# A change to a kernel

A Trainium2 kernel in raw Bass. Each change is traced through the code before it is run; then its result is given, and at the end why.

## The inputs

From the reference program:

~~~python
D_MODEL = 1024
BATCH = 1
SEQ = 128
DEPTH = 2
DEC_BATCH = 1
DEC_SEQ = 256
PAST_LEN = 128
GRID_W = 64
N_MIXERS = 2
N_HYENA_LAYERS = (DEPTH + 1) // 2
N_ATTN_LAYERS = DEPTH // 2
SHORT_CONV = 3
FILTER_HIDDEN = 64
N_BANDS = 16
POS_EMB_DIM = 1 + 2 * N_BANDS
DECAY_TARGET = 1e-2
FAST_DECAY_PCT = 0.3
SLOW_DECAY_PCT = 1.5
N_HEADS = 16
HEAD_DIM = D_MODEL // N_HEADS
WIN_ROWS = 8
WIN_COLS = 16
Q_BLOCK = 128
N_GROUPS = 4
EXPERTS_PER_GROUP = 4
N_EXPERTS = N_GROUPS * EXPERTS_PER_GROUP
TOP_K = 2
D_EXPERT = 512
DEEPNORM_ALPHA = (2 * DEPTH) ** 0.25
DEEPNORM_BETA = (8 * DEPTH) ** -0.25
LN_EPS = 1e-5
kernel_name = 'hybrid_hyena_natten_hmoe_diffusion_step'
~~~

The reference program's inputs, by name, type and shape:

~~~text
x_prompt: float32 [1, 128, 1024]
x_sample: float32 [1, 256, 1024]
cache_k: float32 [1, 1, 16, 128, 64]
cache_v: float32 [1, 1, 16, 128, 64]
c: float32 [1, 1024]
c_ctx: float32 [1024]
w_ada: float32 [2, 1024, 6144]
b_ada: float32 [2, 6144]
ln_g: float32 [2, 2, 1024]
ln_b: float32 [2, 2, 1024]
hy_w_in: float32 [1, 1024, 3072]
hy_b_in: float32 [1, 3072]
hy_conv_w: float32 [1, 3, 3072]
hy_conv_b: float32 [1, 3072]
hy_f_w1: float32 [1, 33, 64]
hy_f_b1: float32 [1, 64]
hy_f_w2: float32 [1, 64, 64]
hy_f_b2: float32 [1, 64]
hy_f_w3: float32 [1, 64, 2048]
hy_f_freq: float32 [1, 64]
hy_decay: float32 [1, 2048]
hy_d: float32 [1, 1024]
hy_w_out: float32 [1, 1024, 1024]
hy_b_out: float32 [1, 1024]
na_w_qkv: float32 [1, 1024, 3072]
na_b_qkv: float32 [1, 3072]
na_rpb: float32 [1, 16, 15, 31]
na_w_out: float32 [1, 1024, 1024]
na_b_out: float32 [1, 1024]
moe_w_group: float32 [2, 1024, 4]
moe_b_group: float32 [2, 4]
moe_w_expert: float32 [2, 1024, 16]
moe_b_expert: float32 [2, 16]
moe_w_up: float32 [2, 16, 1024, 1024]
moe_w_down: float32 [2, 16, 512, 1024]
~~~

## The kernel

This version passes the check below. Parts that the changes do not touch are left out, as marked.

~~~python
import itertools
import math
from contextlib import ExitStack
import numpy as np
import concourse.bass as bass
from concourse import mybir
D = 1024
KT = D // 128
PROMPT, SAMPLE = 128, 256
TOK = PROMPT + SAMPLE
TT = TOK // 128
COND = [0, 1, 1]
# ... lines 13 to 15 left out
GRID_W, ROWS, WIN_ROWS, WIN_COLS = 64, SAMPLE // 64, 8, 16
# ... lines 17 to 28 left out
TOKENS_AT = [slice(1, 1 + PROMPT), *(slice(PROMPT + 2 + k, PROMPT + 2 + k + 255, 2) for k in range(2))]
# ... lines 30 to 34 left out
COND_SEG = [("cond0", 0, 0), ("cond1", 0, 1), ("cond2", 0, 2), ("cond3", 0, 3), ("cond4", 0, 11),
# ... lines 36 to 38 left out
LOAD_ORDER = ["cond0", "cond1", "cond2", "cond3", "in_0", "sb0", "dot0_4", "in_1", "dot0_5", "dot0_6", "in_2", "dot0_7", "in_3", "dot0_8",
# ... lines 40 to 42 left out
LAST_DOTS = [f"dot{l}_{DOTS[l][-1]}" for l in range(DEPTH)]
PIECES = {"out0": OUT_W, "out1": OUT_W, "moe0": MOE_W, "moe1": MOE_W}
W_AT, W_SLOT, W_COUNT, W_PREV = {}, [], [], []
def place_weights():
    free, held, last, loads = list(range(RING)), [], {}, {}
    for name in LOAD_ORDER:
# ... lines 49 to 55 left out
        else:
            slots = []
            for _ in range(n):
# ... lines 59 to 67 left out
            last[slot] = len(W_SLOT) - 1
place_weights()
def ending(l):
    return [(f"out{l}_00", 1), (f"out{l}_01", 1), (f"out{l}_10", 1), (f"xf{l}_0", 2), (f"out{l}_11", 1), (f"logit{l}_0", 1), (f"tok{l}_0", 2),
            (f"out{l}_20", 1), (f"xf{l}_1", 2), (f"out{l}_21", 1), (f"logit{l}_1", 1), (f"tok{l}_1", 2),
# ... lines 73 to 79 stand in the diff
                    if s < 5],
                  ("cond9", 1), ("in_5", 4), ("cond9_sum", 1), ("cond4", 1),
                  ("ut", 6), ("cond4_sum", 1), ("cond5", 1), *[(f"dft{n}", 2) for n in range(6)], ("cond5_sum", 1),
                  ("cond6", 1), ("gm0", 4), ("cond6_sum", 1), ("inv", 8), *ending(0),
                  ("cond7", 1), ("cond8", 1), ("cond7_sum", 1), ("cond8_sum", 1), ("xm1_2", 2), ("xm1_0", 2), ("v_02", 1), ("xm1_1", 2), ("v_00", 1), ("v_01", 1),
                  ("qk", 16), ("v_10", 1), ("v_11", 1), ("v_12", 1), ("kctx", 2), ("gm1a", 2), ("gm1b", 2), *ending(1)]:
    G_AT[_name] = _at
    _at += _n
# ... lines 88 to 92 left out
def bank_of(g):
    if g in APART:
        return APART[g]
    if SIDE_AT <= g < SIDE_END:
        return SIDE_BANKS[(g - SIDE_AT) % 3]
    shift = 0
    for first, fixed, bank in (("out0_00", "xf0_2", 4), ("qk", "qk", 6), ("out1_00", "xf1_2", 4)):
        if g >= G_AT[first]:
            shift = bank - G_AT[fixed] % 8
    return (g + shift) % 8
# ... lines 103 to 105 left out
V_COLS = 312
# ... lines 107 to 109 left out
MC_TRI, MC_ONES, MC_PREF = 0, 128, 256
# ... lines 111 to 120 left out
def shape_constants():
# ... lines 122 to 130 left out
    cp, sp = tables(PROMPT)
# ... lines 132 to 134 left out
    for L in (PROMPT, SAMPLE):
        pos = np.arange(L, dtype=np.float32)[by_parity if L == SAMPLE else slice(None), None]
# ... lines 137 to 147 left out
    moe[:, MC_TRI:MC_TRI + 128] = np.triu(np.ones((128, 128)), 1)
# ... lines 149 to 156 left out
def side_by_side(A, feat, cols):
    vectors = np.concatenate([A[n].reshape(-1, 128) for n in ("b_ada", "c_ctx", "c")]
                             + [A["na_b_qkv"][0, 0:2 * D].reshape(-1, 128)]
# ... lines 160 to 175 left out
def laid_out(A):
    def by_columns(w):
        return np.stack([in_pieces(w[:, at_:at_ + 512], 8)[0] for at_ in range(0, w.shape[1], 512)])
    return {"k_seg": np.stack([in_pieces(A["w_ada"][l][:, 512 * n:512 * n + 512], 8)[0] for _, l, n in COND_SEG]),
# ... lines 180 to 182 left out
def neighbour_bias(rpb):
# ... lines 184 to 186 left out
    row = np.arange(ROWS)
    dr = row[None] - row[:, None] + WIN_ROWS - 1
# ... lines 189 to 194 left out
def build(nc, A, y_prompt, y_sample, new_k, new_v):
# ... lines 196 to 200 left out
    with ctx:
        origin = (nc.sbuf_base + 31) // 32 * 32
        def at(name, shape, offset, dt=f32):
            return nc.alloc_sbuf_tensor_at(name, shape, dt, offset=origin + offset)
# ... lines 205 to 207 left out
        RK = RTOK + 12288
        RM = RK + 24576
        RS = RM + 15872
        ring = [at(f"ring{r}", [128, 4096], r * 16384) for r in range(RING)]
        ring += [at("ring6", [128, 4096], RA), at("ring7", [128, 4096], RA + 16384), at("ring8", [128, 4096], RK + 8192),
                 at("ring9", [128, 4096], RA + 32768), at("ring10", [128, 4096], RS)]
# ... lines 214 to 216 left out
        hsum = at("hsum", [128, 3, D], RA)
        hdif = at("hdif", [128, 3, D], RA + 12288)
# ... lines 219 to 224 left out
        Y = at("Y", [128, 3, 2, D], RA)
        kT = at("kT", [128, KT, TOK], RA + 12288)
        pos_all = at("pos_all", [128, 2, TOK], RK)
        oh_tok = at("oh_tok", [128, 2, TT, SLOT_TOK], RK + 3072)
# ... lines 229 to 235 stand in the diff
        fw3 = at("fw3", [128, D], RTOK)
        ftmp = [at("ftmp0", [128, 2, 512], RTOK + 8192), at("ftmp1", [128, 2, 512], RM + 10240)]
        zt = at("zt", [128, 2, PAD + 1], RM + 10240)
        acc = at("acc", [128, PAD + 1], RM + 10240 + 2 * (PAD + 1) * 4)
# ... lines 240 to 249 left out
        decay = at("decay", [128, 3, 2 * D], RK)
        K = at("K", [128, 3, 2, D], RK)
        rows = at("rows", [128, 2, D], RK)
        row_beta = at("row_beta", [128, D], RA + 12288)
        rows_moe = at("rows_moe", [128, 3, D], RK + 8192)
        PT = at("PT", [128, 2, 2, 384], RK)
        bm = at("bm", [128, 3, 2, 384], RK + 6144)
        vctx = at("vctx", [128, D], RK + 15360)
# ... lines 258 to 262 left out
        kst = at("kst", [128, D], RK + 20480)
# ... lines 264 to 308 left out
        arow_at = [at("arow0", [128, 2, 512], RS + 12288 + 4096), at("arow1", [128, 2, 512], RS + 12288)]
        ytmp = [at("tmp", [128, 2, 512], RM + 10240), at("ytmp1", [128, 2, 512], RS + 12288 + 4096)]
        tmp = ytmp[0]
        o = RS
        x = at("x", [128, TT, D], o); o += 12288
        gate = at("gate", [128, 2, D], o)
        gate_s = at("gate_s", [128, 2, 256], o + 4096)
        bv = at("bv", [128, D], o + 4096)
        slot_gate = at("slot_gate", [128, 256], o + 6144)
        ohT = at("ohT", [128, TT, 128], o + 7168, b16)
        skip = at("skip", [128, D], o); o += 8192
        first = at("first", [128, V_COLS + 136], o); o += 4 * V_COLS + 544
        VT, ident, cols = first[:, 0:V_COLS], first[:, V_COLS:V_COLS + 128], first[:, V_COLS + 128:V_COLS + 136]
# ... lines 322 to 331 left out
        ps = [ctx.enter_context(nc.psum_tensor(f"bank{i}", [128, 512], f32)) for i in range(8)]
# ... lines 333 to 335 left out
        group_ready = sem("group_ready")
        evacuated = [sem(f"evacuated{b}") for b in range(8)]
        first_in, x_in, filt_in, rows_in, rows_moe_in, moe_in, att_in, dft_in, skip_in, skip_ready = (
            sem(n) for n in ("first_in", "x_in", "filt_in", "rows_in", "rows_moe_in", "moe_in", "att_in", "dft_in", "skip_in", "skip_ready"))
# ... lines 340 to 342 left out
        ones_ready, in0_half, row_ready = sem("ones_ready"), sem("in0_half"), sem("row_ready")
# ... lines 344 to 347 left out
        mlp_in, dabs_in, hdif_ready = sem("mlp_in"), sem("dabs_in"), sem("hdif_ready")
# ... lines 349 to 393 left out
        def wait_group(eng, g):
            eng.wait_ge(group_ready, g + 1)
        def wait_evacuated(eng, g):
            eng.wait_ge(evacuated[g % 8], g // 8 + 1)
# ... lines 398 to 401 left out
        def _(sp):
# ... lines 403 to 427 left out
            def wait_slot_free(i):
# ... lines 429 to 431 left out
                for l in range(DEPTH):
# ... lines 433 to 439 left out
                    for r, n in enumerate(DOTS[l]):
                        if j == W_AT[f"dot{l}_{n}"]:
                            sp.wait_ge(dot_done, rows_by_dve(l, r))
                            return
                sp.wait_ge(group_ready, last_group(j) + 1)
# ... lines 445 to 454 left out
            def experts(l):
# ... lines 456 to 460 left out
                for i in range(MOE_W):
# ... lines 462 to 468 left out
                    if e < FIRST:
                        who = slice(e, e + 1)
                    elif c == 0:
                        who = bass.ds(sp.value_load(NBi[0:1, NB_ID + e:NB_ID + e + 1], min_val=0, max_val=EXPERTS - 1), 1)
# ... lines 473 to 482 left out
                    elif slot == RING + 1 or slot == RING + 2:
                        sp.wait_ge(group_ready, G_AT[f"out{l}_21"] + 1)
                        if l == 1:
                            sp.wait_ge(kv_out, 32)
                    elif slot == RING:
                        sp.wait_ge(group_ready, G_AT[f"tok{l}_2"] + 2)
# ... lines 489 to 498 left out
            def rows_after_experts(l):
                piece_used(l, max(i for i in range(MOE_W) if W_SLOT[W_AT[f"moe{l}"] + i] == RING + 2))
                for src, r in ((A["ln_g"][l, 1], 1), (A["ln_b"][l, 1], 2)):
                    sp.dma_start(rows_moe[:, r, :], bass.AP(src.tensor, src.offset, [[0, 128], [1, D]])).then_inc(rows_moe_in, 16)
# ... lines 503 to 505 left out
            def load_named(name):
                kind, _, n = name.partition("_")
                if name.startswith("cond"):
                    cond(int(name[4:]))
                elif name == "in_0":
                    i = W_AT[name]
                    wait_slot_free(i)
                    for b, landed in enumerate((in0_half, w_loaded[W_SLOT[i]])):
                        half = slice(2048 * b, 2048 * b + 2048)
# ... lines 515 to 521 left out
                    load(W_AT[name], A[f"k_ada{l}"][int(n) - DOTS[l][0]])
                else:
                    i = W_AT[name]
                    wait_slot_free(i)
                    sp.dma_start(ring[W_SLOT[i]][:, 0:2 * D], bass.AP(A["k_cond"].tensor, A["k_cond"].offset, [[0, 128], [1, 2 * D]])
# ... lines 527 to 533 stand in the diff
            cond(1)
            cond(2)
            cond(3)
            sp.dma_start(x[:, 0, :], A["x_prompt"][0]).then_inc(x_in, 16)
            sp.dma_start(x[:, 1:3, :], A["x_sample"][0].rearrange("(t p) d -> p t d", p=128)).then_inc(x_in, 16)
            for name in LOAD_ORDER[LOAD_ORDER.index("in_0"):LOAD_ORDER.index("out0")]:
                load_named(name)
                if name == "in_0":
                    sp.dma_start(dft[:], A["k_dft"]).then_inc(dft_in, 16)
                    sp.wait_ge(group_ready, G_AT["decay3"] + 1)
                    sp.dma_start(skip[0:1, :], bass.AP(A["hy_d"].tensor, A["hy_d"].offset, [[D, 1], [1, D]])).then_inc(skip_in, 16)
            for s in range(OUT_W):
                load(W_AT["out0"] + s, A["k_out"][0, s])
            experts(0)
            for name in LOAD_ORDER[LOAD_ORDER.index("cond7"):LOAD_ORDER.index("out1")]:
                if name == "qkv_0":
                    rows_after_experts(0)
                load_named(name)
# ... lines 552 to 555 left out
            for h in range(2):
                hs = slice(h * 512, (h + 1) * 512)
                sp.wait_ge(tile2_done, h + 1)
                sp.dma_start(y_sample[0, 128:256, hs], x[:, 2, hs]).then_inc(y_out, 16)
            for h in range(2):
                hs = slice(h * 512, (h + 1) * 512)
                sp.wait_ge(ln_done, 3 * TT + 1 + h)
                sp.dma_start(y_prompt[0, :, hs], x[:, 0, hs]).then_inc(y_out, 16)
            for h in range(2):
                hs = slice(h * 512, (h + 1) * 512)
# ... lines 566 to 569 left out
        def _(pool):
            def row_to_all(dst, src, n):
                return pool.dma_start(dst, bass.AP(src.tensor, src.offset, [[0, 128], [1, n]]))
# ... lines 573 to 584 left out
            def mirrored(r):
                hs = slice(0, 512)
# ... lines 587 to 591 left out
            for n in range(5):
                h, q = divmod(n, 3)
                hs = slice(h * 512, (h + 1) * 512)
# ... lines 595 to 601 left out
            def load_rows(l, bias):
                row_to_all(rows[:, 0, :], bias, D).then_inc(bv_in, 16)
                row_to_all(rows[:, 1, :], A["ln_g"][l, 0], D).then_inc(rows_in, 16)
            def load_beta(l):
                row_to_all(row_beta[:], A["ln_b"][l, 0], D).then_inc(rows_in, 16)
            def moe_side(l):
# ... lines 608 to 618 left out
                for t in range(TT):
                    for h in range(2):
                        wait_evacuated(pool, G_AT[f"tok{l}_{t}"] + h)
# ... lines 622 to 641 left out
                def load_group(n, column, b):
# ... lines 643 to 645 left out
                    nc.gpsimd.indirect_dma_start(
                        out=group_row[b][:, :], out_offset=None, in_=token_rows[l][:, :],
                        in_offset=bass.IndirectOffsetOnAxis(ap=rows_now[b][:, :], axis=0)).then_inc(S[f"rows{b}_in"], 16)
                pool.wait_ge(S["rows_stored"], 48)
                pool.wait_ge(S["list_ready"], 1)
                load_group(1, slice(1, 2), 1)
                load_group(2, slice(2, 3), 0)
                pool.wait_ge(nb_ready, l + 1)
                pool.wait_ge(evacuated[G_AT[f"gf{l}"] % 8], G_AT[f"gf{l}"] // 8 + 1)
                total = pool.value_load(NBi[0:1, NB_ALL:NB_ALL + 1], min_val=EXPERTS, max_val=MAX_BLOCKS)
                with pool.Fori(0, total >> 1) as i:
                    for b in range(2):
                        pool.wait_ge(S["xgT_ready"], i * 2 + b + 2)
                        load_group(i * 2 + b + 3, bass.ds(i * 2 + b + 3, 1), 1 - b)
            pool.wait_ge(group_ready, G_AT["inv"] + KT)
# ... lines 661 to 664 left out
            row_to_all(bv[:], A["na_b_qkv"][:, 2 * D:3 * D], D).then_inc(bv_in, 16)
# ... lines 666 to 682 left out
            for h in range(2):
                hs = slice(h * 512, (h + 1) * 512)
# ... lines 685 to 689 left out
        def _(pe):
            def bank(g):
                if g >= 8:
                    wait_evacuated(pe, g - 8)
                if SIDE_AT + 3 <= g < SIDE_END:
                    wait_evacuated(pe, g - 3)
                elif SIDE_AT <= g < SIDE_END:
                    for before in range(SIDE_AT - 8, SIDE_AT):
                        if bank_of(before) == bank_of(g):
                            wait_evacuated(pe, before)
# ... lines 700 to 705 stand in the diff
                out = bank(G_AT[name])
                wait_weights(pe, i)
                w = w_view(i, 8, 512)
                for j in range(KT):
                    q = slice(32 * (j % 4), 32 * (j % 4) + 32)
                    last = mm(out[q, :], scond[:, j, :], w[:, j, :], j < 4, j >= 4)
                last.then_inc(group_ready, 1)
            def cond_sum_of(k):
                name, l, n0 = COND_SEG[k]
                out = bank(G_AT[f"{name}_sum"])
                wait_evacuated(pe, G_AT[name])
                for f in range(4):
                    last = mm(out[:, 2 * f:2 * f + 2], arow_at[l][:, n0 % 2, f * 128:(f + 1) * 128], cond_sum[:])
                last.then_inc(group_ready, 1)
            def gates(name, l, first_col, conds=(0, 1)):
                for c in conds:
                    for h in range(2):
                        g = G_AT[name] + 2 * (c - conds[0]) + h
                        out = bank(g)
                        for j in range(4):
                            col = mod[l][:, first_col + 4 * h + j, c:c + 1]
                            last = mm(out[:, j * 128:(j + 1) * 128], col.to_broadcast([128, 128]), ident[:])
                        last.then_inc(group_ready, 1)
            def transpose_tiles(name, src, count):
                for j in range(count):
                    out = bank(G_AT[name] + j)
                    for t in range(TT):
                        last = nc.tensor.transpose(out[:, t * 128:(t + 1) * 128], src[:, t, j * 128:(j + 1) * 128], ident[:])
                    last.then_inc(group_ready, 1)
            def turn_tile(name, src, t):
                for h in range(2):
                    out = bank(G_AT[name] + h)
                    for j in range(4):
                        last = nc.tensor.transpose(out[:, j * 128:(j + 1) * 128], src(4 * h + j, t), ident[:])
                    last.then_inc(group_ready, 1)
            def x_block(j, t):
                return x[:, t, j * 128:(j + 1) * 128]
            def to_tokens(name, src):
                for t in range(TT):
                    for h in range(2):
                        out = bank(G_AT[name] + 2 * t + h)
# ... lines 747 to 770 stand in the diff
            cond_rows_of(0)
            pe.wait_ge(mh_ready, 2)
            pe.wait_ge(filt_in, 32)
            for t in range(TT):
                filter_taps(t)
# ... lines 776 to 782 left out
            def spectrum_into(out, q, h, cos_src, sin_src):
                cs = slice(h * 512, (h + 1) * 512)
                for r, src in enumerate((cos_src, sin_src)):
                    if q == 0:
                        last = mm(out[r][:, :], (Cp, Sp)[r], src[:, 0, cs])
                    else:
                        for k in range(2):
                            last = mm(out[r][:, :], (Cs, Ss)[r][:, k, (q - 1) * 128:q * 128], src[:, 1 + k, cs],
                                      k == 0, k == 1)
                    last.then_inc(group_ready, 1)
            pe.wait_ge(x_in, 32)
            transpose_tiles("xm0", x, KT)
            for s in range(IN_W):
                i = W_AT[f"in_{s}"]
                w = w_view(i, 8, 512)
                if s == 0:
                    pe.wait_ge(in0_half, 16)
                    for k in range(KT):
# ... lines 801 to 803 left out
                        for f in range(4):
                            last = mm(bank(G_AT["in_0"] + f)[:, 0:TOK], w[:, k, f * 128:(f + 1) * 128], hT0[:, k, :], k == 0, k == KT - 1)
                            if k == KT - 1:
                                last.then_inc(group_ready, 1)
                else:
                    wait_weights(pe, i)
                for f in range(4 if s > 0 else 0):
                    out = bank(G_AT[f"in_{s}"] + f)
                    for k in range(KT):
                        last = mm(out[:, 0:TOK], w[:, k, f * 128:(f + 1) * 128], hT0[:, k, :], k == 0, k == KT - 1)
                    last.then_inc(group_ready, 1)
                if s == 0:
                    pe.wait_ge(dft_in, 16)
                    pe.wait_ge(skip_ready, 2)
                    for h in range(2):
                        out = [bank(G_AT["filtK0"] + 2 * h + r) for r in range(2)]
                        spectrum_into(out, 0, h, hsum, hdif)
                    for h in range(2):
                        cs = slice(h * 512, (h + 1) * 512)
                        for r, src in enumerate((hsum, hdif)):
                            for k in range(2):
                                mm(bank(G_AT[f"filtK{1 + h}"] + 2 * r + k)[:, :], (Cs, Ss)[r][:, k, 0:128], src[:, 1 + k, cs]
                                   ).then_inc(group_ready, 1)
# ... lines 827 to 836 left out
            for n in range(6):
                out = [bank(G_AT[f"dft{n}"] + r) for r in range(2)]
# ... lines 839 to 844 left out
            def prompt_back(j):
                out = bank(G_AT["inv"] + j)
                js = slice(j * 128, (j + 1) * 128)
                mm(out[:, 0:128], Y[:, 0, 0, js], Cpi, True, False)
                mm(out[:, 0:128], Y[:, 0, 1, js], Spi, False, True)
            def sample_back(j):
                out = ps[bank_of(G_AT["inv"] + j)]
                js = slice(j * 128, (j + 1) * 128)
                for part, src in enumerate((K[:, 0, :, js], Y[:, 2, :, js])):
                    cols_of = slice(128 * part, 128 * part + 128)
                    for r in range(2):
                        last = mm(out[:, 128 + 128 * part:256 + 128 * part], src[:, r, :], (Ci, Si)[r][:, cols_of], r == 0, r == 1)
                last.then_inc(group_ready, 1)
# ... lines 858 to 869 left out
            def project_out(l, src):
                def half(t, h):
# ... lines 872 to 874 left out
                    out = bank(G_AT[f"out{l}_{t}{h}"])
                    for k in range(KT):
                        last = mm(out[:, :], src[:, k, t * 128:(t + 1) * 128], w[:, k, :], k == 0, k == KT - 1)
                    last.then_inc(group_ready, 1)
                def turn(t):
                    for h in range(2):
                        out = bank(G_AT[f"xf{l}_{t}"] + h)
# ... lines 882 to 884 left out
                        last.then_inc(group_ready, 1)
                def logits(t):
                    out = bank(G_AT[f"logit{l}_{t}"])
                    for h in range(2):
                        wait_evacuated(pe, G_AT[f"xf{l}_{t}"] + h)
                        for k in range(4 * h, 4 * h + 4):
                            last = mm(out[:, 0:20], hT[:, k, t * 128:(t + 1) * 128], wr[:, k, :], k == 0, k == KT - 1)
                    last.then_inc(group_ready, 1)
# ... lines 893 to 915 left out
                last.then_inc(group_ready, 1)
# ... lines 917 to 919 left out
            def moe(l):
# ... lines 921 to 933 left out
                tri, ones = mc[:, MC_TRI:MC_TRI + 128], mc[:, MC_ONES:MC_ONES + 128]
# ... lines 935 to 938 left out
                last.then_inc(group_ready, 1)
# ... lines 940 to 1059 left out
            def value_steps(h, t, ks):
# ... lines 1061 to 1064 left out
                if k == KT - 1:
                    last.then_inc(group_ready, 1)
# ... lines 1067 to 1079 left out
            for s in range(4):
# ... lines 1081 to 1083 left out
                for f in range(4):
# ... lines 1085 to 1091 left out
                    last.then_inc(group_ready, 1)
            wait_weights(pe, W_AT["qkv_5"])
            def new_keys():
                for h in range(2):
# ... lines 1096 to 1098 left out
                    last.then_inc(group_ready, 1)
            units = TT * PAIRS
            def scores(u):
# ... lines 1102 to 1117 left out
                d = [slice(DH * i, DH * i + DH) for i in range(2)]
                q = [qT[d[i], j, t * 128:(t + 1) * 128] for i in range(2)]
                if t == 0:
                    for i in range(2):
                        last = mm(S[i][:, 0:PROMPT], q[i], kT[d[i], j, 0:PROMPT])
                else:
                    for i in range(2):
                        mm(S[i][:, 0:SAMPLE], q[i], kT[d[i], j, PROMPT:TOK])
                    for i in range(2):
                        last = mm(S[i][:, SAMPLE:SAMPLE + PAST], q[i], kctxT[d[i], j, :])
                last.then_inc(s_ready, 1)
            def flip(u):
# ... lines 1130 to 1139 left out
                for i in range(2):
                    if u < PAIRS:
                        last = nc.tensor.transpose(ps[4][:, i * 128:(i + 1) * 128], Pp[:, u % 3, i, :], ident[:])
                    for c in range(0 if u < PAIRS else 3):
                        cs = slice(c * 128, (c + 1) * 128)
                        last = nc.tensor.transpose(ps[4 + i][:, cs], P[:, u % 3, i, cs], ident[:])
                last.then_inc(t_ready, 1)
            def weigh(u):
# ... lines 1148 to 1157 left out
                for c, val in enumerate(values):
                    for i in range(2):
                        hs = slice((2 * j + i) * DH, (2 * j + i + 1) * DH)
                        last = mm(ps[6 + quad % 2][DH * i:DH * i + DH, (u % 4) * 128:(u % 4 + 1) * 128], val[:, hs],
                                  PT[:, u % 2, i, c * 128:(c + 1) * 128], c == 0, c == len(values) - 1)
                last.then_inc(pv_done, 1)
            for s in range(TT * KT):
# ... lines 1165 to 1172 left out
                if k == 0:
                    bank(G_AT[f"v_1{t}"])
# ... lines 1175 to 1194 left out
        def _(act):
# ... lines 1196 to 1199 left out
            def cond_rows_copied(k):
# ... lines 1201 to 1203 left out
                nc.scalar.activation(arow_at[l][:, n0 % 2, :], ps[bank_of(g)][:, :], ACT.Copy).then_inc(evacuated[g % 8], 1)
            def cond_sum_copied(k):
                name, l, n0 = COND_SEG[k]
                g = G_AT[f"{name}_sum"]
                wait_group(act, g)
                nc.scalar.activation(mod[l][:, 4 * n0:4 * n0 + 4, :].rearrange("p f c -> p (f c)"), ps[bank_of(g)][:, 0:8],
                                     ACT.Copy).then_inc(evacuated[g % 8], 1)
            def decays(t):
# ... lines 1212 to 1217 stand in the diff
                wait_evacuated(act, G_AT[f"decay{c}"])
            decays(0)
            cond_rows_copied(0)
            decays(1)
# ... lines 1222 to 1229 left out
            def condition_rows(l):
                wait_weights(act, W_AT[f"sb{l}"])
                both = cond_rows(l)[:, 0:2 * D]
                nc.scalar.activation(both, both, ACT.Silu).then_inc(sb_ready, 1)
            def spectrum_copied(q, r, h, g):
                wait_group(act, g)
                nc.scalar.activation(K[:, q, r, h * 512:(h + 1) * 512], ps[bank_of(g)][:, :], ACT.Copy).then_inc(evacuated[g % 8], 1)
            def modulate_odd(name, l, shift, scale, dst=hT):
                for j in range(1, KT, 2):
                    g = G_AT[name] + j
                    wait_group(act, g)
                    for c, (a, b) in enumerate(((0, PROMPT), (PROMPT, TOK))):
                        last = nc.scalar.activation(dst[:, j, a:b], ps[bank_of(g)][:, a:b], ACT.Identity,
                                                    bias=mod[l][:, shift + j, c:c + 1], scale=mod[l][:, scale + j, c:c + 1])
                    last.then_inc(evacuated[g % 8], 1)
# ... lines 1245 to 1259 left out
            for n in range(24):
# ... lines 1261 to 1264 left out
                for a, b, at_ in SEQ_AT:
                    last = nc.scalar.activation(zt[:, n % 2, at_:at_ + b - a], ps[bank_of(g)][:, a:b], ACT.Identity,
                                                bias=VT[:, V_BIN + n:V_BIN + n + 1])
                last.then_inc(evacuated[g % 8], 1)
# ... lines 1269 to 1282 left out
            for n in range(6):
                g = G_AT["ut"] + n
                wait_group(act, g)
                nc.scalar.activation(tok[:, n // 2, (n % 2) * 512:(n % 2 + 1) * 512], ps[bank_of(g)][:, :], ACT.Copy
                                     ).then_inc(evacuated[g % 8], 1)
# ... lines 1288 to 1292 left out
            for n in range(4):
# ... lines 1294 to 1297 left out
                nc.scalar.activation(gate[:, n // 2, (n % 2) * 512:(n % 2 + 1) * 512], ps[bank_of(g)][:, :], ACT.Copy
                                     ).then_inc(evacuated[g % 8], 1)
# ... lines 1300 to 1305 left out
            def center_tile(n, t):
                act.wait_ge(mean_ready, norm_place(n, t))
                spans = [(x[:, t, hs], hs) for hs in (slice(0, 512), slice(512, 1024))] if n % 2 == 0 else bank_spans(t)
# ... lines 1309 to 1312 left out
            def modulate_upper(name, l, shift, scale, t):
# ... lines 1314 to 1316 left out
                for j in range(4):
                    last = nc.scalar.activation(hT[:, 4 + j, t * 128:(t + 1) * 128], ps[bank_of(g)][:, j * 128:(j + 1) * 128], ACT.Identity,
                                                bias=mod[l][:, shift + 4 + j, c:c + 1], scale=mod[l][:, scale + 4 + j, c:c + 1])
                last.then_inc(evacuated[g % 8], 1)
            def rows_of(l, t):
                for h in range(2):
                    g = G_AT[f"tok{l}_{t}"] + h
                    wait_group(act, g)
                    nc.scalar.activation(tok[:, t, :].rearrange("a (j m p) -> a m j p", j=4, m=KT)[:, 4 * h:4 * h + 4, :, :],
                                         ps[bank_of(g)][:, :].rearrange("a (m j p) -> a m j p", m=4, j=4), ACT.Copy
                                         ).then_inc(evacuated[g % 8], 1)
            def moe(l):
# ... lines 1329 to 1339 left out
                nc.scalar.activation(gate_s[:].rearrange("p c n -> p (c n)"), ps[bank_of(g)][:, :], ACT.Copy).then_inc(evacuated[g % 8], 1)
                nc.scalar.activation(eye_alpha[:], ident[:], ACT.Copy, scale=ALPHA).then_inc(eye_ready, 1)
# ... lines 1342 to 1349 left out
                for k in range(2):
                    nc.scalar.activation(pos_all[:, k, :], ps[6 + k][:, 0:TOK], ACT.Copy).then_inc(spread_evac, 1)
# ... lines 1352 to 1377 left out
                nc.scalar.activation(sd[:, 1, 0:1], credit[:, 7:8], ACT.Copy).then_inc(rows_landed, 1)
# ... lines 1379 to 1382 left out
            for j in range(KT):
                g = G_AT["qk"] + KT + j
                wait_group(act, g)
                nc.scalar.activation(kT[:, j, :], ps[bank_of(g)][:, 0:TOK], ACT.Identity,
                                     bias=VT[:, V_BQK + KT + j:V_BQK + KT + j + 1]).then_inc(evacuated[g % 8], 1)
# ... lines 1388 to 1392 left out
            def keys_out():
                for h in range(2):
                    g = G_AT["kctx"] + h
                    wait_group(act, g)
                    nc.scalar.activation(kst[:, h * 512:(h + 1) * 512], ps[bank_of(g)][:, :], ACT.Copy).then_inc(evacuated[g % 8], 1)
# ... lines 1398 to 1401 left out
            def gates_copied(name, c):
                for h in range(2):
                    g = G_AT[name] + h
                    wait_group(act, g)
                    nc.scalar.activation(gate[:, c, h * 512:(h + 1) * 512], ps[bank_of(g)][:, :], ACT.Copy).then_inc(evacuated[g % 8], 1)
            units = TT * PAIRS
            def exponentials(u):
                for i in range(2):
                    m = slice(2 * u + i, 2 * u + i + 1)
# ... lines 1411 to 1420 left out
            def turned(u):
# ... lines 1422 to 1424 left out
                if u < PAIRS:
                    nc.scalar.activation(PT[:, u % 2, :, 0:128], ps[4][:, 0:256].rearrange("p (i n) -> p i n", i=2), ACT.Copy
                                         ).then_inc(pt_ready[0], 1)
                else:
                    nc.scalar.activation(PT[:, u % 2, 0, :], ps[4][:, 0:384], ACT.Copy).then_inc(pt_ready[0], 1)
# ... lines 1430 to 1449 left out
        @block.vector
        def _(dve):
            v = nc.vector
            steps = [0]
            def link(ins):
# ... lines 1455 to 1463 stand in the diff
            def cond_done(l, first, to, seg):
                if seg is not None:
                    wait_all_evacuated(dve, seg)
                link(v.tensor_tensor(mod[l][:, first:to, :], mod[l][:, first:to, :],
                                     VT[:, V_ADA + 48 * l + first:V_ADA + 48 * l + to].unsqueeze(2
# ... lines 1469 to 1478 left out
            def dot_row(l, r):
                p, q = divmod(r, 4)
                n = DOTS[l][p]
                i = W_AT[f"dot{l}_{n}"]
# ... lines 1483 to 1486 left out
                scratch = cond_rows(l)[:, 2 * D:3 * D]
                for c in range(2):
                    ins = v.tensor_tensor_reduce(scratch, w_view(i, 4, D)[:, q, :], cond_rows(l)[:, c * D:(c + 1) * D], 1.0, 0.0,
                                                 ALU.mult, ALU.add, mod[l][:, 4 * n + q, c:c + 1])
                    if q == 3 and c == 1:
                        ins.then_inc(dot_done, 1)
# ... lines 1493 to 1501 stand in the diff
            c2 = float(np.round((two_pi - c1) * 2 ** 20) / 2 ** 20)
            c3 = float(np.float32(two_pi - c1 - c2))
            magic = float(1.5 * 2 ** 23)
            for n in range(2):
                g = G_AT[f"mlp{n}"]
                wait_group(dve, g)
                p = slice(0, FH * (n + 1))
                arg, rnd = marg[p, :], mrnd[p, :]
                v.tensor_scalar(arg, ps[bank_of(g)][p, 0:TOK], fcol[p, n:n + 1], fcol[p, 2:3], ALU.add, ALU.mult
                                ).then_inc(evacuated[g % 8], 1)
                wait_evacuated(dve, g)
                link(v.tensor_scalar(rnd, arg, 1.0 / two_pi, magic, ALU.mult, ALU.add))
                link(v.tensor_scalar_add(rnd, rnd, -magic))
# ... lines 1515 to 1524 stand in the diff
                    n = 2 * t + h
                    hs = slice(h * 512, (h + 1) * 512)
                    g = G_AT[f"filt{t}"] + 2 * h
                    if n >= 2:
                        dve.wait_ge(hdif_ready, n - 1)
                    for d in range(2):
                        wait_group(dve, g + d)
                        v.tensor_tensor(ftmp[n % 2][:, d, :], ps[bank_of(g + d)][:, :],
                                        decay[:, t, d * D + h * 512:d * D + (h + 1) * 512], ALU.mult
                                        ).then_inc(evacuated[(g + d) % 8], 1)
# ... lines 1535 to 1541 left out
            def sample_spectrum(h):
                hs = slice(h * 512, (h + 1) * 512)
                for r in range(2):
                    g = G_AT[f"filtK{1 + h}"] + 2 * r
                    wait_evacuated(dve, g + 1)
                    even, odd = ps[bank_of(g)][:, :], K[:, 2, r, hs]
                    v.tensor_tensor(K[:, 1, r, hs], even, odd, ALU.add)
                    a, b = ((even, odd), (odd, even))[r]
                    v.tensor_tensor(odd, a, b, ALU.subtract).then_inc(evacuated[g % 8], 1)
            cond_done(0, 0, 16, G_AT["cond3_sum"] + 1)
            v.memset(credit[:, 3:4], 0.0).then_inc(mod_ready, 1)
            def modulate_even(name, l, shift, scale, dst=hT):
                for j in range(0, KT, 2):
                    g = G_AT[name] + j
                    wait_group(dve, g)
                    for c, (a, b) in enumerate(((0, PROMPT), (PROMPT, TOK))):
                        last = v.tensor_scalar(dst[:, j, a:b], ps[bank_of(g)][:, a:b], mod[l][:, scale + j, c:c + 1],
                                               mod[l][:, shift + j, c:c + 1], ALU.mult, ALU.add)
                    last.then_inc(evacuated[g % 8], 1)
# ... lines 1561 to 1589 left out
            for n in range(6):
                h, q = divmod(n, 3)
                hs = slice(h * 512, (h + 1) * 512)
# ... lines 1593 to 1600 left out
                v.tensor_tensor(Y[:, q, 1, hs], uc[:, :], K[:, q, 1, hs], ALU.mult).then_inc(evacuated[gc % 8], 1)
                dve.wait_ge(evacuated[gc % 8], gc // 8 + 1)
                v.tensor_tensor(ytmp[n % 2][:, 1, :], us[:, :], K[:, q, 0, hs], ALU.mult).then_inc(evacuated[(gc + 1) % 8], 1)
# ... lines 1604 to 1610 left out
            for r in range(2):
                hs = slice(512, 1024)
# ... lines 1613 to 1622 left out
            for j in range(KT):
                g = G_AT["inv"] + j
                wait_group(dve, g)
                v.tensor_tensor(yT[:, j, 0:PROMPT], ps[bank_of(g)][:, 0:PROMPT], x0T[:, j, 1:1 + PROMPT], ALU.mult)
                v.tensor_tensor(yT[:, j, PROMPT:].rearrange("p (m s) -> p s m", s=2),
                                ps[bank_of(g)][:, PROMPT:TOK].rearrange("p (s m) -> p s m", s=2),
                                x0T[:, j, PROMPT + 2:PROMPT + 2 + SAMPLE].rearrange("p (m s) -> p s m", s=2), ALU.mult
                                ).then_inc(evacuated[g % 8], 1)
# ... lines 1631 to 1642 left out
            def modulate_lower(name, l, shift, scale, t, half=0):
# ... lines 1644 to 1650 left out
                last.then_inc(evacuated[g % 8], 1)
            def add_logits(l, t):
# ... lines 1653 to 1656 left out
                ins.then_inc(evacuated[g % 8], 1)
                dve.wait_ge(evacuated[g % 8], g // 8 + 1)
            def residual(l):
# ... lines 1660 to 1670 left out
                def add_projection(t):
                    for h in range(OUT_W):
# ... lines 1673 to 1675 left out
                        v.tensor_tensor(tmp[:, h, :], ps[bank_of(g)][:, :], gate[:, COND[t], hs], ALU.mult).then_inc(evacuated[g % 8], 1)
# ... lines 1677 to 1682 left out
                for t in range(TT):
# ... lines 1684 to 1691 left out
                    wait_group(dve, G_AT[f"xf{l}_{t}"] + 1)
# ... lines 1693 to 1704 left out
            def moe(l):
# ... lines 1706 to 1744 left out
                v.scalar_tensor_tensor(out=pos[:], in0=nbase[:, 16:32].unsqueeze(1).to_broadcast([128, TT, 16]),
                                       scalar=float(SLOT_TOK), in1=rk, op0=ALU.mult, op1=ALU.add).then_inc(evacuated[g % 8], 1)
# ... lines 1747 to 1876 left out
            def values(h, t):
# ... lines 1878 to 1880 left out
                v.tensor_tensor(tok[:, t, hs], ps[bank_of(g)][:, :], bv[:, hs], ALU.add).then_inc(evacuated[g % 8], 1)
# ... lines 1882 to 1894 left out
            for j in range(KT):
                g = G_AT["qk"] + j
                wait_group(dve, g)
                v.tensor_scalar(qT[:, j, :], ps[bank_of(g)][:, 0:TOK], VT[:, V_BQK + j:V_BQK + j + 1], DH ** -0.5,
                                ALU.add, ALU.mult).then_inc(evacuated[g % 8], 1)
# ... lines 1900 to 1991 left out
~~~

## The check

Each version is built for the chip and then run in the instruction-level simulator with its race detector on. The run must end, and the outputs must be finite and agree with the reference within bounds. A version can fail by a data race, a semaphore race, a deadlock, NaN or inf, wrong values, a read of memory that it has not written, or a refusal by the build. The simulator fills memory that was never written with NaN and refuses most reads of bytes that still belong to an earlier tile.

## Change 1, to the kernel above

~~~diff
--- before.py
+++ after.py
@@ -73,7 +73,7 @@
             (f"gf{l}", 1), (f"xf{l}_2", 2), (f"logit{l}_2", 1), (f"tok{l}_2", 2), (f"rank{l}", 1)]
 G_AT = {}
 _at = 0
-for _name, _n in [("mlp0", 1), ("decay0", 1), ("decay1", 1), ("mlp1", 1), ("decay2", 1), ("decay3", 1),
+for _name, _n in [("mlp0", 1), *[(f"decay{c}", 1) for c in range(4)], ("mlp1", 1),
                   ("cond0", 1), ("filt0", 4), ("cond0_sum", 1), ("cond1", 1), ("filt1", 4), ("cond1_sum", 1),
                   ("cond2", 1), ("filt2", 4), ("cond2_sum", 1), ("cond3", 1), ("cond3_sum", 1), ("xm0", 8),
                   *[p for s in range(IN_W) for p in ((f"in_{s}", 4), *([(f"filtK{q}", 4) for q in range(3)] if s == 0 else []))
@@ -229,7 +229,8 @@
         in_weight = at("in_weight", [128, 2 * TT, LIST], RK + 3840)
         x0T = at("x0T", [128, KT, PAD], RX0)
         dabs = at("dabs", [128, 2 * D], RX0)
-        ones = at("ones", [1, 128], RS + 12288)
+        sel = at("sel", [128, 128], RS + 12288)
+        rates = at("rates", [128, 512], RS + 12288 + 512)
         mh2 = at("mh2", [128, TOK], RX0 + 8192)
         qT = at("qT", [128, KT, TOK], RX0)
         tok = at("tok", [128, TT, D], RTOK)
@@ -527,7 +528,9 @@
                                  ).then_inc(w_loaded[W_SLOT[i]], 16)
             sp.dma_start(first[:], A["k_first"]).then_inc(first_in, 16)
             sp.dma_start(mlp[:], A["k_mlp"]).then_inc(mlp_in, 16)
-            sp.dma_start(dabs[0:1, :], bass.AP(A["hy_decay"].tensor, A["hy_decay"].offset, [[0, 1], [1, 2 * D]])).then_inc(dabs_in, 16)
+            for c in range(4):
+                sp.dma_start(rates[32 * c:32 * c + 32, :], bass.AP(A["hy_decay"].tensor, A["hy_decay"].offset + 512 * c, [[0, 32], [1, 512]])
+                             ).then_inc(dabs_in, 16)
             for d in range(2):
                 sp.dma_start(fw3[d * FH:(d + 1) * FH, :], A["hy_f_w3"][0][:, d * D:(d + 1) * D]).then_inc(filt_in, 16)
             cond(0)
@@ -700,6 +703,9 @@
                 return ps[bank_of(g)]
             def mm(out, lhsT, rhs, first=True, last=True):
                 return nc.tensor.matmul(out, lhsT, rhs, start=first, stop=last)
+            def keep_busy(free_bank, n):
+                for _ in range(n):
+                    mm(free_bank[:, 0:128], ident[:], ident[:])
             def cond_rows_of(k):
                 name, l, n0 = COND_SEG[k]
                 i = W_AT[name]
@@ -747,24 +753,29 @@
                         for j in range(4):
                             last = nc.tensor.transpose(out[:, j * 128:(j + 1) * 128], src(4 * h + j, t), ident[:])
                         last.then_inc(group_ready, 1)
+            def selectors_turned(n):
+                for _ in range(n):
+                    mm(ps[7][:, 0:128], sel[:], sel[:])
+            pe.wait_ge(ones_ready, 4)
+            selectors_turned(7)
             pe.wait_ge(mlp_in, 16)
             mm(bank(G_AT["mlp0"])[0:FH, 0:TOK], fw1, feat).then_inc(group_ready, 1)
             pe.wait_ge(row_ready, 1)
-            pe.wait_ge(ones_ready, 1)
             def spread_decay(c):
-                mm(bank(G_AT[f"decay{c}"])[:, :], ones[:], dabs[0:1, 512 * c:512 * c + 512]).then_inc(group_ready, 1)
+                q = slice(32 * c, 32 * c + 32)
+                mm(bank(G_AT[f"decay{c}"])[:, :], sel[q, :], rates[q, :]).then_inc(group_ready, 1)
             def filter_taps(t):
                 for h in range(2):
                     for d in range(2):
                         f = slice(d * FH, (d + 1) * FH)
                         mm(bank(G_AT[f"filt{t}"] + 2 * h + d)[:, :], mh2[f, t * 128:(t + 1) * 128],
                            fw3[f, h * 512:(h + 1) * 512]).then_inc(group_ready, 1)
-            spread_decay(0)
-            spread_decay(1)
+            for c in range(4):
+                spread_decay(c)
+            selectors_turned(10)
             pe.wait_ge(mh_ready, 1)
             mm(bank(G_AT["mlp1"])[:, 0:TOK], fw2, mh1[:]).then_inc(group_ready, 1)
-            spread_decay(2)
-            spread_decay(3)
+            selectors_turned(8)
             pe.wait_ge(first_in, 16)
             pe.wait_ge(scond_ready, 1)
             pe.wait_ge(cond_sum_ready, 1)
@@ -1212,6 +1223,10 @@
                 nc.scalar.activation(decay[:, t, :], dabs[:], ACT.Exp, scale=cols[:, t:t + 1]).then_inc(decay_ready, 1)
             act.wait_ge(marg_ready, 1)
             nc.scalar.activation(mh1[:], marg[0:FH, :], ACT.Sin).then_inc(mh_ready, 1)
+            for c in range(4):
+                g = G_AT[f"decay{c}"]
+                wait_group(act, g)
+                nc.scalar.activation(dabs[:, 512 * c:512 * c + 512], ps[bank_of(g)][:, :], ACT.Copy).then_inc(evacuated[g % 8], 1)
             act.wait_ge(marg_ready, 2)
             nc.scalar.activation(mh2[:], marg[:], ACT.Sin).then_inc(mh_ready, 1)
             for c in range(4):
@@ -1455,9 +1470,11 @@
                 steps[0] += 1
                 ins.then_inc(dve_step, 1)
                 dve.wait_ge(dve_step, steps[0])
+            link(v.memset(sel[:], 0.0))
+            for c in range(4):
+                v.memset(sel[32 * c:32 * c + 1, :], 1.0).then_inc(ones_ready, 1)
             v.memset(scond[:], 0.0).then_inc(scond_zero, 1)
             v.memset(credit[:, 7:8], LN_EPS).then_inc(eps_ready, 1)
-            v.memset(ones[:], 1.0).then_inc(ones_ready, 1)
             dve.wait_ge(first_in, 16)
             v.tensor_reduce(cond_sum[:], ident[:].rearrange("p (j m) -> p m j", m=32)[:, 0:2, :], AX, ALU.add
                             ).then_inc(cond_sum_ready, 1)
@@ -1493,9 +1510,8 @@
                         dve.wait_ge(dot_done, rows_by_dve(l, p))
                     else:
                         link(ins)
-            dve.wait_ge(dabs_in, 16)
-            row = dabs[0:1, :]
-            v.scalar_tensor_tensor(out=row, in0=row, scalar=-1.0, in1=row, op0=ALU.mult, op1=ALU.max).then_inc(row_ready, 1)
+            dve.wait_ge(dabs_in, 64)
+            v.scalar_tensor_tensor(out=rates[:], in0=rates[:], scalar=-1.0, in1=rates[:], op0=ALU.mult, op1=ALU.max).then_inc(row_ready, 1)
             dve.wait_ge(mlp_in, 16)
             two_pi = 2.0 * math.pi
             c1 = float(np.float32(6.28125))
@@ -1515,10 +1531,6 @@
                 for c in (c1, c2, c3):
                     link(v.scalar_tensor_tensor(out=arg, in0=rnd, scalar=-c, in1=arg, op0=ALU.mult, op1=ALU.add))
                 v.tensor_scalar(arg, arg, 3.1415925, -3.1415925, ALU.min, ALU.max).then_inc(marg_ready, 1)
-                for c in (2 * n, 2 * n + 1):
-                    g = G_AT[f"decay{c}"]
-                    wait_group(dve, g)
-                    v.tensor_copy(dabs[:, 512 * c:512 * c + 512], ps[bank_of(g)][:, :]).then_inc(evacuated[g % 8], 1)
             for t in range(TT):
                 dve.wait_ge(decay_ready, t + 1)
                 for h in range(2):
~~~

### Trace

1. Hunks in order.
 - Group list: the `decay0..3` groups become adjacent, and `mlp1` follows them.
 - Buffers: `ones` [1,128] at RS+12288 becomes `sel` [128,128] at the same offset, plus `rates` [128,512] at RS+12800.
 - SP: four DMAs fill `rates`, each adding 16 to `dabs_in`.
 - PE: `keep_busy` is defined.
 - PE: `selectors_turned(n)` writes `ps[7][:, 0:128]` from `sel`. It is called with 7, 10 and 8. `spread_decay` uses 32-row slices, and the four calls come together. The `ones_ready` wait becomes 4.
 - ACT: four Copies from the decay banks into `dabs`, between the two Sin activations.
 - DVE: memsets of `sel`, each of the four one-row memsets adding 1 to `ones_ready`.
 - DVE: the absolute value is taken on `rates` after `dabs_in` 64.
 - DVE: the `tensor_copy` evacuations are removed.

2. Group numbers. `mlp0`=0, `decay0..3`=1..4, `mlp1`=5, `cond0`=6, `filt0`=7..10. Before, `decay3` was 5 and `mlp1` was 3. The total of six is unchanged, so `cond0` and everything after keep their numbers. With shift 0, `bank_of` gives banks 0 to 5 for these groups; `APART`'s contents are left out. PE now issues mlp0, decay0..3, mlp1, the same order as the numbers, so `group_ready` counts to 5 at decay3 and to 6 at mlp1.

3. Who fills `sel` before PE reads it? `link(v.memset(sel[:], 0.0))` waits for its own completion. Then `sel[32 * c:32 * c + 1, :]` is set at rows 0, 32, 64 and 96, each with `.then_inc(ones_ready, 1)`. PE does `pe.wait_ge(ones_ready, 4)` before `selectors_turned(7)`. All four increments are needed, so the first reads are ordered after every write.

4. Values of the spread. For c=0, K is partitions 0:32 and only row 0 of `sel` holds ones, so the output is `rates[0, n]` on all 128 outputs. For c=3, the rows are 96:128 and row 96 selects. The DMAs give rows 32c..32c+31 the 512 values at offset 512*c, all written, so the zero rows multiply finite data. `dve.wait_ge(dabs_in, 64)` needs all four DMAs in full. The operation max(-x, x) overlaps exactly in place, and `row_ready` gates PE. Values agree with the old row.

5. PE operand rules. Row starts 0, 32, 64 and 96 match the row tiles. The Trainium skill warns that different row tiles must not write one PSUM bank at the same time. Here the four tiles write banks 1, 2, 3 and 4, and bank 7 is written only by the full-array matmuls. No clash shows.

6. Does bank 7 hurt a later group? Its first owner is g=7, the first `filt0` group, issued on PE after all three `selectors_turned` calls. The skill states that matmuls complete in program order, and `start` is True by default in `mm`. The dummy product is never read, so it is overwritten.

7. ACT evacuations. ACT waits `marg_ready` 1, runs Sin, then waits groups 1 to 4 and copies to `dabs`, adding to `evacuated[1..4]`. The next lines, `wait_evacuated(act, G_AT[f"decay{c}"])`, order these before `decays(0)`. Cycle check: DVE produces marg 1 from mlp0, PE produces decay0..3 without waiting on ACT's `mh_ready`, and mlp1 waits `mh_ready` 1, which precedes the copies. DVE's second marg needs mlp1, and ACT waits for it only after the copies. No cycle. `dabs` spans RX0..RX0+8192 and `mh2` starts at RX0+8192, so they do not meet.

8. `rates` and `sel` lie where other tensors lie. In the layout `x` takes 12288 bytes from RS, so `skip` [128,D] begins at RS+12288 and covers 4096 bytes. `sel` covers RS+12288..12800 and `rates` RS+12800..14848, both inside `skip`. `arow1` also starts there, but cond0's segment is `("cond0", 0, 0)`, so it goes to `arow0` at RS+16384. The early overlap to test is `skip`.

9. When is `skip` written? SP issues, after in_0 and dft:
 `sp.wait_ge(group_ready, G_AT["decay3"] + 1)` followed by `sp.dma_start(skip[0:1, :], ...)`.
 That wait is now for 5. The write covers partition 0, RS+12288..16384, including all 512 bytes of `sel[0, :]` and `rates[0, :]`.

10. Is every read of those bytes over by group 5? For `rates`, yes: the last reader is the decay3 matmul, which raises the count to 5. For `sel`, no. After the spread loop PE issues `selectors_turned(10)`, then waits `mh_ready` 1, issues mlp1 (group 5, count 6), then issues `selectors_turned(8)`. All 18 matmuls read `sel[:]`, partition 0 included, and come after the increment that releases SP. They carry no increment. In the old code the last reader of `ones` was decay3 itself, so this wait was exactly enough.

11. Could another SP wait hold the DMA back? Before it SP issues first, mlp, rates, fw3, cond 0..3, x, in_0 and dft. The printed waits are `wait_slot_free` for in_0 and the decay3 wait. `ring` has RING base entries before "ring6", so RING is 6; four one-segment cond loads leave a base slot for in_0, though the placement lines and the `cond` body are left out. Any wait on cond0 or later would have to be in those lines; none is printed. The new DVE and ACT code adds none either.

12. Is it near in time? The ten matmuls follow the increment immediately, and the last eight wait for a chain of DVE range reduction and Sin steps. The DMA starts on the release of count 5, and its roughly 2 µs of fixed cost gives no ordering. The result goes only to scratch bank 7, so wrong output would not follow; the conflict is in the access itself.

13. Remaining places. `keep_busy` has no printed caller. The removed DVE copies took their decay waits along, and ACT now supplies the `evacuated` increments. The later use of `skip` is in left-out lines.

14. Weighing. Values, counts and progress hold up. The one fault is the unordered pair: PE's reads of `sel[0, :]` in `selectors_turned(10)` and `selectors_turned(8)` against SP's DMA write of `skip[0:1, :]`, released by `decay3`. Nothing printed orders them on any schedule, so the race detector should report a data race first. A hidden SP wait is the only way out.

Verdict before the run: it fails with a data race (chance of passing: 8 in 100).

### Result

The version failed with a data race.

~~~text
RaceCondition: Single-core race (core 0)
WRITE(skip_162) without proper synchronization with prior op READ(sel_76) which is PE instruction #21, but this WRITE is only synchronized with PE instructions through #12. The current op is SDMA packets on HWDGE queue of SP (qSPDynamicHW) engines 0 (#17 on engine 0).
Prior Instruction I-1713 :  PE Matmult out=[dt.float32@bank7_set:[[512, 128], [1, 128]]] in=[dt.float32@sel_76_set:[[128, 128], [1, 128]], dt.float32@sel_76_set:[[128, 128], [1, 128]]] start_tensor_calc=True stop_tensor_calc=True tile_size=(128, 128) tile_position=(0, 0) 
Current Instruction I-195 :  SP DMACopy wait:S[group_ready]>=5 out=[dt.float32@skip_162_set:[[1024, 1], [1, 1024]]] in=[dt.float32@in_hy_d_set:[[1024, 1], [1, 1024]]] queue=qSPDynamicHW mode=Copy oob_is_err=True cce_op=AluOpType.bypass single_packet=False ant_dge_precooked=True  update:S[skip_in]+=16
~~~

## Trying a fix

Step 10 found it: `skip_162` overwrites `sel_76` after `group_ready` 5. PE #12 is decay3 (7+1+4); #21 is the ninth of `selectors_turned(10)`. The wait must also cover the later eight; `mlp1` precedes them, `cond0` follows all, so its count 7 is the earliest sufficient.

~~~diff
--- before.py
+++ after.py
@@ -544,5 +544,5 @@
                 if name == "in_0":
                     sp.dma_start(dft[:], A["k_dft"]).then_inc(dft_in, 16)
-                    sp.wait_ge(group_ready, G_AT["decay3"] + 1)
+                    sp.wait_ge(group_ready, G_AT["cond0"] + 1)
                     sp.dma_start(skip[0:1, :], bass.AP(A["hy_d"].tensor, A["hy_d"].offset, [[D, 1], [1, D]])).then_inc(skip_in, 16)
             for s in range(OUT_W):
~~~

The increment of `cond0` follows all 25 selector matmuls in PE order, so every read of `sel` and `rates` ends before the DMA starts. The new risk is a cycle. `cond(0)` is issued before this wait, and `skip_ready` is needed only at `filtK0`, after `cond0`, so none shows. Left-out producers of `scond_ready` or left-out users of the same bytes remain a small risk. Chance of passing: 90 in 100.

The patched version passed the check.

The pass confirms that `group_ready` 7 orders the `skip` write after all reads of `sel`, and that the wait closes no cycle in the simulator; the patched version was not run on a chip. It cures the fault and keeps the whole change. The price is a later wait: the `skip` load and the `sb0` load after it now wait for `mlp1` and `cond0`. A semaphore on the last matmul of `selectors_turned(8)`, or free bytes for `sel`, should also do; neither was run.

## Why change 1 failed

The rule behind the message is that a write must be ordered after every earlier read of its bytes. Between PE's reads and SP's DMA only a semaphore gives that order. Before the change decay3 was itself the last reader of `ones`, so the wait on it sufficed.

On a chip the dummies could read mixed bytes, but their bank 7 result is never read, and the first filt0 group overwrites it with its default `start`. Only the checker objects (not run on a chip).

The trace in hindsight. The forecast before the run was right. Step 10 decided it, after step 9 had tied the wait for 5 to the write over partition 0. The failing run settles step 11's doubt: no left-out SP wait, in `cond` or the slot placement, orders the write. That step's ring placement and step 6's bank for group 7, with `APART` unprinted, rested on left-out lines. The patched version passed with one wait moved, so steps 4 and 7, on values and progress, hold in the simulator and no second fault was hidden.

To carry over. When reads are added to a buffer whose bytes a later write reuses, recheck that the write is still ordered after the last of them, even if what they compute is discarded. For a write on another engine, or by a DMA that another engine issues, the wait must cover an increment carried by the last reader or ordered after it.
